# Rebuffering of the adaLN modulation weight loads: a split half-buffer for the Vector engine, two alternating buffers for the Scalar/GpSimd pair

A Trainium2 kernel in raw Bass, reviewed for correctness before it was run.

## The reference

~~~python
import math
import jax, jax.numpy as jnp
from jax import lax
import numpy as np
D_MODEL = 1024
BATCH = 1
SEQ = 512
DEPTH = 2
CHUNK = 64
N_A_LAYERS = DEPTH // 2
N_B_LAYERS = DEPTH - N_A_LAYERS
SSM_EXPAND = 2
SSM_D_INNER = SSM_EXPAND * D_MODEL
SSM_HEAD_DIM = 64
SSM_HEADS = SSM_D_INNER // SSM_HEAD_DIM
SSM_GROUPS = 4
SSM_STATE = 128
SSM_CONV = 4
SSM_GN = SSM_GROUPS * SSM_STATE
SSM_CONV_DIM = SSM_D_INNER + 2 * SSM_GN
SSM_IN_DIM = SSM_D_INNER + SSM_CONV_DIM + SSM_HEADS
ATTN_HEAD_DIM = 64
ATTN_HEADS = D_MODEL // ATTN_HEAD_DIM
Q_BLOCK = 128
N_EXPERTS = 64
TOP_K = 8
N_EXPERT_GROUPS = 8
TOPK_GROUPS = 4
EXPERT_DIM = D_MODEL // 8
SHARED_DIM = EXPERT_DIM
ROUTED_SCALE = 2.5
EXPERT_BLOCK = 8
DN_ALPHA = (2.0 * DEPTH) ** 0.25
DN_BETA = (8.0 * DEPTH) ** -0.25
LN_EPS = 1e-5
RMS_EPS = 1e-5
kernel_name = "yoco_mamba2_fox_moe_deepnorm_adaln"
F32 = jnp.float32
def layer_norm(x, g, b):
    xf = x.astype(F32)
    mu = jnp.mean(xf, axis=-1, keepdims=True)
    var = jnp.mean(jnp.square(xf - mu), axis=-1, keepdims=True)
    return ((xf - mu) * lax.rsqrt(var + LN_EPS)).astype(x.dtype) * g + b
def rms_norm(x, w):
    xf = x.astype(F32)
    return (xf * lax.rsqrt(jnp.mean(xf * xf, axis=-1, keepdims=True) + RMS_EPS)).astype(x.dtype) * w
def modulate(x, shift, scale):
    return x * (1 + scale[:, None, :]) + shift[:, None, :]
def causal_depthwise_conv(u, w, b):
    ch = u.shape[-1]
    y = lax.conv_general_dilated(
        u, w[:, None, :].astype(u.dtype), window_strides=(1,),
        padding=[(SSM_CONV - 1, 0)], dimension_numbers=('NWC', 'WIO', 'NWC'),
        feature_group_count=ch)
    return y + b
def ssd_chunked_scan(xs, dt, A, Bm, Cm):
    bsz, L, H, P = xs.shape
    G, N = SSM_GROUPS, SSM_STATE
    R = H // G
    nc = L // CHUNK
    xdt = (xs.astype(F32) * dt[..., None]).reshape(bsz, nc, CHUNK, G, R, P)
    dA = (dt * A).reshape(bsz, nc, CHUNK, G, R)
    Bc = Bm.astype(F32).reshape(bsz, nc, CHUNK, G, N)
    Cc = Cm.astype(F32).reshape(bsz, nc, CHUNK, G, N)
    causal = jnp.tril(jnp.ones((CHUNK, CHUNK), dtype=bool))
    def step(state, inp):
        xdt_c, dA_c, B_c, C_c = inp
        acum = jnp.cumsum(dA_c, axis=1)
        seg = acum[:, :, None] - acum[:, None, :]
        decay = jnp.exp(jnp.where(causal[None, :, :, None, None], seg, -jnp.inf))
        cb = jnp.einsum('blgn,bsgn->blsg', C_c, B_c)
        y_diag = jnp.einsum('blsg,blsgr,bsgrp->blgrp', cb, decay, xdt_c)
        y_off = jnp.einsum('blgn,bgrpn,blgr->blgrp', C_c, state, jnp.exp(acum))
        to_end = jnp.exp(acum[:, -1:] - acum)
        new_state = (state * jnp.exp(acum[:, -1])[..., None, None]
                     + jnp.einsum('bsgn,bsgr,bsgrp->bgrpn', B_c, to_end, xdt_c))
        return new_state, y_diag + y_off
    init = jnp.zeros((bsz, G, R, P, N), F32)
    seq_first = lambda a: jnp.moveaxis(a, 1, 0)
    _, ys = lax.scan(step, init, (seq_first(xdt), seq_first(dA), seq_first(Bc), seq_first(Cc)))
    return jnp.moveaxis(ys, 0, 1).reshape(bsz, L, H, P).astype(xs.dtype)
def mamba2_mixer(h, w_in, conv_w, conv_b, dt_bias, a_log, d_skip, norm_w, w_out):
    bsz, L, _ = h.shape
    proj = h @ w_in
    z = proj[..., :SSM_D_INNER]
    xbc = proj[..., SSM_D_INNER:SSM_D_INNER + SSM_CONV_DIM]
    dt_raw = proj[..., SSM_D_INNER + SSM_CONV_DIM:]
    xbc = jax.nn.silu(causal_depthwise_conv(xbc, conv_w, conv_b))
    xs = xbc[..., :SSM_D_INNER].reshape(bsz, L, SSM_HEADS, SSM_HEAD_DIM)
    Bm = xbc[..., SSM_D_INNER:SSM_D_INNER + SSM_GN].reshape(bsz, L, SSM_GROUPS, SSM_STATE)
    Cm = xbc[..., SSM_D_INNER + SSM_GN:].reshape(bsz, L, SSM_GROUPS, SSM_STATE)
    dt = jax.nn.softplus((dt_raw + dt_bias).astype(F32))
    A = -jnp.exp(a_log.astype(F32))
    y = ssd_chunked_scan(xs, dt, A, Bm, Cm)
    y = y + d_skip[:, None] * xs
    y = y.reshape(bsz, L, SSM_D_INNER) * jax.nn.silu(z)
    y = rms_norm(y, norm_w)
    return y @ w_out
def shared_kv(x_a, cond, kv_ada_w, kv_ada_b, kv_w, kv_fb):
    bsz, L, _ = x_a.shape
    shift, scale = jnp.split(cond @ kv_ada_w + kv_ada_b, 2, axis=-1)
    u = modulate(x_a, shift, scale)
    proj = u @ kv_w
    k = proj[..., :D_MODEL].reshape(bsz, L, ATTN_HEADS, ATTN_HEAD_DIM)
    v = proj[..., D_MODEL:2 * D_MODEL].reshape(bsz, L, ATTN_HEADS, ATTN_HEAD_DIM)
    log_f = jax.nn.log_sigmoid((proj[..., 2 * D_MODEL:] + kv_fb).astype(F32))
    cum_f = jnp.cumsum(log_f, axis=1)
    return k, v, jnp.moveaxis(cum_f, 2, 1)
def forgetting_attention(h, w_q, w_o, k, v, cum_f):
    bsz, L, _ = h.shape
    q = (h @ w_q).reshape(bsz, L, ATTN_HEADS, ATTN_HEAD_DIM)
    scale = ATTN_HEAD_DIM ** -0.5
    outs = []
    for i in range(L // Q_BLOCK):
        q0, q1 = i * Q_BLOCK, (i + 1) * Q_BLOCK
        logits = jnp.einsum('bqhd,bkhd->bhqk', q[:, q0:q1], k[:, :q1]).astype(F32) * scale
        logits = logits + cum_f[:, :, q0:q1, None] - cum_f[:, :, None, :q1]
        mask = (q0 + jnp.arange(Q_BLOCK))[:, None] >= jnp.arange(q1)[None, :]
        logits = jnp.where(mask, logits, -jnp.inf)
        p = jax.nn.softmax(logits, axis=-1).astype(v.dtype)
        outs.append(jnp.einsum('bhqk,bkhd->bqhd', p, v[:, :q1]))
    o = jnp.concatenate(outs, axis=1).reshape(bsz, L, D_MODEL)
    return o @ w_o
def moe_ffn(h, w_router, router_bias, w1, w3, w2, ws1, ws3, ws2):
    bsz, L, dm = h.shape
    t = h.reshape(-1, dm)
    T = t.shape[0]
    scores = jax.nn.sigmoid((t @ w_router).astype(F32))
    sel = scores + router_bias.astype(F32)
    grp = sel.reshape(T, N_EXPERT_GROUPS, N_EXPERTS // N_EXPERT_GROUPS)
    grp_score = jnp.sum(lax.top_k(grp, 2)[0], axis=-1)
    _, gidx = lax.top_k(grp_score, TOPK_GROUPS)
    gmask = jnp.sum(jax.nn.one_hot(gidx, N_EXPERT_GROUPS, dtype=F32), axis=1)
    emask = jnp.repeat(gmask, N_EXPERTS // N_EXPERT_GROUPS, axis=1) > 0
    _, eidx = lax.top_k(jnp.where(emask, sel, -jnp.inf), TOP_K)
    wsel = jnp.take_along_axis(scores, eidx, axis=1)
    wsel = wsel / jnp.sum(wsel, axis=-1, keepdims=True) * ROUTED_SCALE
    gate = jnp.einsum('tk,tke->te', wsel, jax.nn.one_hot(eidx, N_EXPERTS, dtype=F32)).astype(h.dtype)
    out = (jax.nn.silu(t @ ws1) * (t @ ws3)) @ ws2
    for e0 in range(0, N_EXPERTS, EXPERT_BLOCK):
        sl = slice(e0, e0 + EXPERT_BLOCK)
        a = jax.nn.silu(jnp.einsum('td,edf->tef', t, w1[sl])) * jnp.einsum('td,edf->tef', t, w3[sl])
        out = out + jnp.einsum('tef,efd->td', a * gate[:, sl, None], w2[sl])
    return out.reshape(bsz, L, dm)
def setup_inputs(seed: int = 0) -> dict:
    key = jax.random.key(seed)
    ks = iter(jax.random.split(key, 48))
    D = D_MODEL
    fan = D ** -0.5
    def nrm(shape, scale):
        return jax.random.normal(next(ks), shape, F32) * scale
    x = nrm((BATCH, SEQ, D), 1.0)
    c = nrm((BATCH, D), 1.0)
    ada_w = nrm((DEPTH, D, 6 * D), 0.2 * fan)
    ada_b = nrm((DEPTH, 6 * D), 0.02)
    ln1_g = 1.0 + nrm((DEPTH, D), 0.05)
    ln1_b = nrm((DEPTH, D), 0.02)
    ln2_g = 1.0 + nrm((DEPTH, D), 0.05)
    ln2_b = nrm((DEPTH, D), 0.02)
    ssm_w_in = nrm((N_A_LAYERS, D, SSM_IN_DIM), fan)
    ssm_conv_w = nrm((N_A_LAYERS, SSM_CONV, SSM_CONV_DIM), SSM_CONV ** -0.5)
    ssm_conv_b = nrm((N_A_LAYERS, SSM_CONV_DIM), 0.02)
    dt0 = jnp.exp(jax.random.uniform(next(ks), (N_A_LAYERS, SSM_HEADS), F32,
                                     minval=math.log(1e-3), maxval=math.log(1e-1)))
    ssm_dt_bias = dt0 + jnp.log(-jnp.expm1(-dt0))
    ssm_a_log = jnp.log(jax.random.uniform(next(ks), (N_A_LAYERS, SSM_HEADS), F32, minval=1.0, maxval=16.0))
    ssm_d = 1.0 + nrm((N_A_LAYERS, SSM_HEADS), 0.1)
    ssm_norm_w = 1.0 + nrm((N_A_LAYERS, SSM_D_INNER), 0.05)
    ssm_w_out = nrm((N_A_LAYERS, SSM_D_INNER, D), SSM_D_INNER ** -0.5 * DN_BETA)
    kv_ada_w = nrm((D, 2 * D), 0.2 * fan)
    kv_ada_b = nrm((2 * D,), 0.02)
    kv_w = jnp.concatenate([nrm((D, D), fan), nrm((D, D), fan * DN_BETA),
                            nrm((D, ATTN_HEADS), fan)], axis=-1)
    kv_fb = jax.random.uniform(next(ks), (ATTN_HEADS,), F32, minval=1.0, maxval=5.0)
    attn_w_q = nrm((N_B_LAYERS, D, D), fan)
    attn_w_o = nrm((N_B_LAYERS, D, D), fan * DN_BETA)
    moe_w_router = nrm((DEPTH, D, N_EXPERTS), fan)
    moe_bias = nrm((DEPTH, N_EXPERTS), 0.01)
    moe_w1 = nrm((DEPTH, N_EXPERTS, D, EXPERT_DIM), fan)
    moe_w3 = nrm((DEPTH, N_EXPERTS, D, EXPERT_DIM), fan)
    moe_w2 = nrm((DEPTH, N_EXPERTS, EXPERT_DIM, D), EXPERT_DIM ** -0.5 * DN_BETA)
    moe_ws1 = nrm((DEPTH, D, SHARED_DIM), fan)
    moe_ws3 = nrm((DEPTH, D, SHARED_DIM), fan)
    moe_ws2 = nrm((DEPTH, SHARED_DIM, D), SHARED_DIM ** -0.5 * DN_BETA)
    return {"x": x, "c": c, "ada_w": ada_w, "ada_b": ada_b,
            "ln1_g": ln1_g, "ln1_b": ln1_b, "ln2_g": ln2_g, "ln2_b": ln2_b,
            "ssm_w_in": ssm_w_in, "ssm_conv_w": ssm_conv_w, "ssm_conv_b": ssm_conv_b,
            "ssm_dt_bias": ssm_dt_bias, "ssm_a_log": ssm_a_log, "ssm_d": ssm_d,
            "ssm_norm_w": ssm_norm_w, "ssm_w_out": ssm_w_out,
            "kv_ada_w": kv_ada_w, "kv_ada_b": kv_ada_b, "kv_w": kv_w, "kv_fb": kv_fb,
            "attn_w_q": attn_w_q, "attn_w_o": attn_w_o,
            "moe_w_router": moe_w_router, "moe_bias": moe_bias,
            "moe_w1": moe_w1, "moe_w3": moe_w3, "moe_w2": moe_w2,
            "moe_ws1": moe_ws1, "moe_ws3": moe_ws3, "moe_ws2": moe_ws2}
def reference(x, c, ada_w, ada_b, ln1_g, ln1_b, ln2_g, ln2_b,
              ssm_w_in, ssm_conv_w, ssm_conv_b, ssm_dt_bias, ssm_a_log, ssm_d,
              ssm_norm_w, ssm_w_out, kv_ada_w, kv_ada_b, kv_w, kv_fb,
              attn_w_q, attn_w_o, moe_w_router, moe_bias,
              moe_w1, moe_w3, moe_w2, moe_ws1, moe_ws3, moe_ws2):
    cond = jax.nn.silu(c)
    k_sh = v_sh = cf_sh = None
    for layer in range(DEPTH):
        mod = cond @ ada_w[layer] + ada_b[layer]
        shift1, scale1, gate1, shift2, scale2, gate2 = jnp.split(mod, 6, axis=-1)
        h = modulate(x, shift1, scale1)
        if layer < N_A_LAYERS:
            a = layer
            y = mamba2_mixer(h, ssm_w_in[a], ssm_conv_w[a], ssm_conv_b[a], ssm_dt_bias[a],
                             ssm_a_log[a], ssm_d[a], ssm_norm_w[a], ssm_w_out[a])
        else:
            b = layer - N_A_LAYERS
            y = forgetting_attention(h, attn_w_q[b], attn_w_o[b], k_sh, v_sh, cf_sh)
        x = layer_norm(DN_ALPHA * x + (1 + gate1[:, None, :]) * y, ln1_g[layer], ln1_b[layer])
        h = modulate(x, shift2, scale2)
        y = moe_ffn(h, moe_w_router[layer], moe_bias[layer], moe_w1[layer], moe_w3[layer],
                    moe_w2[layer], moe_ws1[layer], moe_ws3[layer], moe_ws2[layer])
        x = layer_norm(DN_ALPHA * x + (1 + gate2[:, None, :]) * y, ln2_g[layer], ln2_b[layer])
        if layer == N_A_LAYERS - 1:
            k_sh, v_sh, cf_sh = shared_kv(x, cond, kv_ada_w, kv_ada_b, kv_w, kv_fb)
    return x
_drawn_inputs = setup_inputs
def setup_inputs(seed=0):
    import zlib
    import numpy as np
    out = dict(_drawn_inputs(seed))
    spreads = {}
    factors = {'kv_ada_b': 4.597}
    for name, (base, spread) in spreads.items():
        noise = np.random.default_rng([zlib.crc32(name.encode()), seed]).standard_normal(out[name].shape)
        drawn = base * np.exp(spread * noise) if base else spread * noise
        out[name] = __import__('jax').numpy.asarray(drawn.astype(out[name].dtype))
    for name, factor in factors.items():
        out[name] = (out[name] * factor).astype(out[name].dtype)
    return out
~~~

## The kernel before

This version passed the check below.

Parts that the change does not touch are left out, as marked.

~~~python
from contextlib import ExitStack
import concourse.bass as bass
from concourse import mybir
F32 = mybir.dt.float32
BF16 = mybir.dt.bfloat16
I32 = mybir.dt.int32
ALU = mybir.AluOpType
ACT = mybir.ActivationFunctionType
AX = mybir.AxisListType.X
P = 128
D = 1024
S = 512
T = S // P
KC = D // P
DI = 2048
HEADS = 32
HD = 64
GROUPS = 4
NST = 128
GH = HEADS // GROUPS
GW = GH * HD
GN = GROUPS * NST
CONV = 4
XBC = DI + 2 * GN
XT = DI // P
CT = XBC // P
AH = 16
E = 64
EG = 8
EPG = E // EG
TOPG = 4
TOPK = 8
F = D // 8
ROUTED_SCALE = 2.5
ALPHA = 4.0 ** 0.25
EPS = 1e-5
ASCALE = HD ** -0.5
BIG = 1.0e30
RING = 3
SLOTS = 8
NOWHERE = 2 * S * TOPK
def trunk(nc, x, c, ada_w, ada_b, ln1_g, ln1_b, ln2_g, ln2_b, ssm_w_in, ssm_conv_w, ssm_conv_b,
          ssm_dt_bias, ssm_a_log, ssm_d, ssm_norm_w, ssm_w_out, kv_ada_w, kv_ada_b, kv_w, kv_fb,
          attn_w_q, attn_w_o, moe_w_router, moe_bias, moe_w1, moe_w3, moe_w2, moe_ws1, moe_ws3,
          moe_ws2, out, phases=4, cap=P):
    ctx = ExitStack()
    with ctx:
        def sb(name, shape, dt=F32):
            return ctx.enter_context(nc.sbuf_tensor(name, shape, dt))
        def sem(name):
            return ctx.enter_context(nc.semaphore(name))
        KB = 256
        arena = sb("arena", [P, 191 * KB])
        def view(kb, *dims):
            n = 1
            for d in dims:
                n *= d
            v = arena[:, int(kb * KB):int(kb * KB) + n]
            names = "abcd"[:len(dims)]
            if len(dims) == 1:
                return v
            return v.rearrange(f"p ({' '.join(names)}) -> p {' '.join(names)}",
                               **dict(zip(names[1:], dims[1:])))
        X = view(0, T, D)
        HT = view(16, KC, S)
        ring = [view(143 + 16 * r, KC, 512) for r in range(RING)]
        exp_w = [view(95 + 12 * r, 3, 1024) for r in range(SLOTS)]
        xbcT = view(32, CT, S)
        zs = view(80, T, DI)
        ada_w_in = [view(80 + 16 * i, KC, 512) for i in range(2)]
        ada_acc = [view(116 + 2 * i, 512) for i in range(2)]
        conv_acc = [view(112 + 2 * i, S) for i in range(2)]
        xdt = [view(112 + 2 * i, GW) for i in range(2)]
        xsD = [view(116 + 2 * i, GW) for i in range(2)]
        xdte = [view(120 + 2 * i, GW) for i in range(2)]
        decay = [view(124 + 2 * i, 4 * P) for i in range(2)]
        mixm = [view(128 + 2 * i, 4 * P) for i in range(2)]
        stepm = [view(132 + 0.5 * i, P) for i in range(8)]
        Btok = [view(136 + 0.5 * i, P) for i in range(2)]
        CBm = [view(137 + 0.5 * i, P) for i in range(2)]
        state = view(16, GROUPS, GW)
        yg = [view(24 + 2 * i, GW) for i in range(2)]
        yoff = [view(28 + 2 * i, GW) for i in range(2)]
        sq_out = zs
        kT = view(32, KC, S)
        vtok = view(48, T, D)
        qT = view(64, KC, S)
        otok = view(80, T, D)
# ... lines 89 to 97 left out
        SH = view(48, T, D)
# ... lines 99 to 115 left out
        def view_b(kb, *dims):
            v = view(kb, dims[0] * dims[1] // 2).bitcast(BF16)
            return v.rearrange("p (a b) -> p a b", b=dims[1])
        mask_b = view_b(73, T, E)
        onehot = [view_b(73.5 + i, T, P) for i in range(2)]
# ... lines 121 to 129 left out
        bcs = sb("bcs", [P, 240])
        condT = sb("condT", [P, KC])
        mod = sb("mod", [P, 112])
        wdt = view(139, KC, HEADS)
# ... lines 134 to 160 left out
        V = sb("V", [P, T, E, 3], BF16)
# ... lines 162 to 169 left out
        psum = ctx.enter_context(nc.psum_tensor("psum", [P, 8, 512], F32))
        rows_dram = nc.dram_tensor("h2_rows", [S, D], F32, kind="Internal").ap()
        part_dram = nc.dram_tensor("expert_rows", [S * TOPK, D], F32, kind="Internal").ap()
        c_col = cols[:, 0, 0:8]
        modb = cols[:, 0, 8:120]
        convw = cols[:, 1, 0:CONV * CT].rearrange("p (k j) -> p k j", k=CONV)
        convb = cols[:, 1, CONV * CT:CONV * CT + CT]
        normw = cols[:, 2, 0:XT]
        dtb_bc, alog_bc, dsk_bc, fb_bc = bcs[:, 0:32], bcs[:, 32:64], bcs[:, 64:96], bcs[:, 96:112]
        rb_bc = [bcs[:, 112:176], bcs[:, 176:240]]
        MODC = {(l, v): 48 * l + 8 * v for l in range(2) for v in range(6)}
        MODC[("kv", 0)], MODC[("kv", 1)] = 96, 104
        SHIFT1, SCALE1, GATE1, SHIFT2, SCALE2, GATE2 = range(6)
        filled = [sem(f"filled{b}") for b in range(8)]
        drained = [sem(f"drained{b}") for b in range(8)]
        ring_in = [sem(f"ring_in{r}") for r in range(RING)]
        exp_in = [sem(f"exp_in{r}") for r in range(SLOTS)]
        rows_in_sem = sem("rows_in")
        small_in = sem("small_in")
        ada_in = [sem(f"ada_in{i}") for i in range(2)]
        ada_scaled = sem("ada_scaled")
        ada_summed = [sem(f"ada_summed{i}") for i in range(2)]
        x_in = sem("x_in")
        consts = sem("consts")
        act_step = sem("act_step")
        dve_step = sem("dve_step")
        pool_step = sem("pool_step")
        vec_cols = sem("vec_cols")
        cond_ready = sem("cond_ready")
        acc_ready = sem("acc_ready")
        conv_done = sem("conv_done")
        soft_act = sem("soft_act")
        soft_dve = sem("soft_dve")
        dA_ready = sem("dA_ready")
        exps_ready = sem("exps_ready")
        stepm_ready = sem("stepm_ready")
        xdt_ready = sem("xdt_ready")
        xdte_ready = sem("xdte_ready")
# ... lines 208 to 247 left out
        MARK = {}
        PART = ([], [])
        def until_filled(eng, key):
            b, n = MARK[key]
            eng.wait_ge(filled[b], n)
            return psum[:, b, :]
        def until_drained(eng, key):
            b, n = MARK[key]
            eng.wait_ge(drained[b], n)
        MORE = S // P - 1
# ... lines 258 to 264 left out
        items = []
        def cols_of(w, n0, n=512):
            return w.rearrange("(k p) n -> p k n", p=P)[:, :, n0:n0 + n]
        w_in = ssm_w_in[0]
        for n, blk in enumerate([4, 5, 0, 1, 2, 3, "z0", "z1", "z2", "z3"]):
# ... lines 270 to 278 left out
        ADA_FIRST, ADA_BESIDE = 4, 4
        def ada_beside(n, half):
            at = ADA_FIRST + ADA_BESIDE * n + 2 * half
            return range(at, at + 2)
# ... lines 283 to 289 left out
        CONSTS = 10
        ROWS = 7 * 16
        SMALL = 9 * 16
        TILES = [slice(P * t, P * t + P) for t in range(T)]
        NQ = T * GROUPS
        NG = E // SLOTS
# ... lines 296 to 302 left out
        def _(pe):
# ... lines 304 to 321 left out
            def ada(a):
                l, blk = ada_blocks[a]
                b = 4 + a % 2
                pe.wait_ge(ada_summed[a % 2], a // 2 + 1)
                ps = claim(b)
                for j in range(4):
# ... lines 328 to 458 left out
            NQ = T * GROUPS
# ... lines 460 to 484 left out
            def experts(l):
# ... lines 486 to 492 left out
                for t in range(T):
                    turned(("h2T", l), t)
                pe.wait_ge(wr_in, 16 * l) if l else None
                ps = claim(6)
                for t in range(T):
# ... lines 498 to 582 left out
                NG = E // SLOTS
# ... lines 584 to 627 left out
            def attention():
# ... lines 629 to 729 left out
                NU = AH * T
# ... lines 731 to 759 left out
        def _(act):
            def move(key, dst, func=ACT.Copy, **kw):
                ps = until_filled(act, key)
                act.activation(dst, ps, func, **kw).then_inc(drained[MARK[key][0]], 1)
            def move_turned(name, half, dst):
                for t in range(T):
                    ps = until_filled(act, (name, t, half))
                    act.activation(dst[:, 4 * half:4 * half + 4, TILES[t]], ps.rearrange("p (a b) -> p a b", a=4),
                                   ACT.Copy).then_inc(drained[MARK[(name, t, half)][0]], 1)
            def move_modulated(name, half, dst, scale, shift):
                for t in range(T):
                    ps = until_filled(act, (name, t, half))
                    for j in range(4):
                        k = 4 * half + j
                        ins = act.activation(dst[:, k, TILES[t]], ps[:, P * j:P * j + P], ACT.Identity,
                                             scale=mod[:, scale + k:scale + k + 1], bias=mod[:, shift + k:shift + k + 1])
                    ins.then_inc(drained[MARK[(name, t, half)][0]], 1)
            def until_mod(l, v):
                until_drained(act, ("mod", l, (8 * v) // 4))
                until_drained(act, ("mod", l, (8 * v) // 4 + 1))
            def move_spread(name, dst):
                for half in range(2):
                    move((name, half), dst[:, 512 * half:512 * half + 512])
            soft = [0]
            def softplus_act(x, n, x_done):
                x_done()
                act.activation(sp[0][:, 0:n], x, ACT.Abs).then_inc(soft_act, 1)
                soft[0] += 1
                act.wait_ge(soft_act, soft[0])
                act.activation(sp[0][:, 0:n], sp[0][:, 0:n], ACT.Exp, scale=-1.0).then_inc(soft_act, 1)
                soft[0] += 1
            def softplus_ln(n, m):
                act.wait_ge(soft_dve, m)
                act.activation(sp[2][:, 0:n], sp[1][:, 0:n], ACT.Ln).then_inc(soft_act, 1)
                soft[0] += 1
            def ada_scale(a):
                act.wait_ge(ada_in[1], 16 * (a // 2 + 1))
                for k in range(KC):
                    ins = act.activation(ada_w_in[1][:, k, :], ada_w_in[1][:, k, :], ACT.Copy, scale=condT[:, k:k + 1])
                ins.then_inc(ada_scaled, 1)
            until_drained(act, "vecs")
            act.activation(condT[:, :], c_col, ACT.Silu).then_inc(cond_ready, 1)
            act.wait_ge(cond_ready, 1)
            for a in range(1, ADA_FIRST, 2):
                ada_scale(a)
            for v in (SHIFT1, SCALE1):
                until_mod(0, v)
            move_modulated("hT0", 0, HT, MODC[(0, SCALE1)], MODC[(0, SHIFT1)])
            act.wait_ge(small_in, SMALL)
            act.activation(negA[:, :], alog_bc, ACT.Exp).then_inc(soft_act, 1)
            soft[0] += 1
            softplus_act(dtx[:, :, :].rearrange("p a b -> p (a b)"), P, lambda: until_drained(act, "dt"))
            softplus_ln(P, 1)
            waiting = []
            def finish_conv():
                if waiting:
                    j, n = waiting.pop()
# ... lines 817 to 819 left out
            for key in stream_order():
                if key[0] == "xbc":
                    for j in range(4 * key[1], 4 * key[1] + 4):
                        if n % 2 == 0:
                            ada_scale(ada_beside(n // 4, n % 4 // 2)[1])
                        ps = until_filled(act, ("xbc", j))
                        if n >= 2:
                            act.wait_ge(conv_done, n - 1)
                        act.activation(conv_acc[n % 2], ps, ACT.Identity, scale=convw[:, CONV - 1, j:j + 1],
                                       bias=convb[:, j:j + 1]).then_inc(acc_ready, 1)
                        finish_conv()
                        waiting.append((j, n))
                        n += 1
                elif key[0] == "z":
                    finish_conv()
                    if key[1] == 0:
                        for i in range(2):
                            act.wait_ge(ada_summed[i], len(ada_blocks) // 2)
                    for t in range(T):
                        move(("z", key[1], t), zs[:, t, 512 * key[1]:512 * key[1] + 512], ACT.Silu)
# ... lines 840 to 858 left out
            def move_y(ch):
                for g in range(2):
                    ps = until_filled(act, ("yT", ch, g))
                    for j in range(4):
                        k = 4 * g + j
                        ins = act.activation(xbcT[:, k, TILES[ch]], ps[:, P * j:P * j + P], ACT.Copy,
                                             scale=normw[:, k:k + 1])
                    ins.then_inc(drained[MARK[("yT", ch, g)][0]], 1)
            scan_exps(0)
# ... lines 868 to 883 left out
            def experts(l):
# ... lines 885 to 896 left out
                def rows_in(g, u):
                    act.wait_ge(filled[0], base[0] + SLOTS * g + u + 1)
                    act.activation(xeT[u % 2][:, 0:4, :], psum[:, 0, :].rearrange("p (a b) -> p a b", a=4),
                                   ACT.Copy).then_inc(drained[0], 1)
                def gelu(g, u):
                    b = 1 + u % 2
                    act.wait_ge(filled[b], base[b] + 4 * g + u // 2 + 1)
                    act.activation(s1[u % 2], psum[:, b, 0:P], ACT.Silu).then_inc(drained[b], 1)
                def rows_out(g, u, first=False):
                    act.wait_ge(filled[3], base[3] + SLOTS * g + u + 1)
                    if not (first and u < 2 and l == 0):
                        act.wait_ge(y_out[u % 2], 16 * (4 * g + u // 2) + 16 * (E // 2) * l)
                    act.activation(yrow[u % 2][:, 0:512], psum[:, 3, :], ACT.Copy).then_inc(drained[3], 1)
                def group(g, first=False, last=False):
                    for u in range(SLOTS):
# ... lines 912 to 924 left out
                def more_blocks():
                    done = more[l]
                    def unit(i):
                        act.wait_ge(done["turned"], i + 1)
                        act.activation(xeT[0][:, 0:4, :], psum[:, 0, :].rearrange("p (a b) -> p a b", a=4),
                                       ACT.Copy).then_inc(done["moved"], 1)
                        act.wait_ge(done["up"], i + 1)
                        act.activation(s1[0], psum[:, 2, 0:P], ACT.Silu).then_inc(done["silu"], 1)
                        act.wait_ge(done["down"], i + 1)
                        act.activation(yrow[0][:, 0:512], psum[:, 4, :], ACT.Copy).then_inc(done["yrow"], 1)
                    for b in range(MORE):
                        with act.Fori(0, E) as e:
# ... lines 937 to 939 left out
            def attention():
                move_spread(("g1", 1), g1bc)
                for v in (0, 1):
                    until_mod("kv", v)
                move_modulated("uT", 0, HT, MODC[("kv", 1)], MODC[("kv", 0)])
                softplus_act(dts[:, 0:2, :].rearrange("p a b -> p (a b)"), T * AH, lambda: act.wait_ge(soft_dve, 9))
                for j in range(0, KC, 2):
# ... lines 947 to 958 left out
                def scaled(n):
# ... lines 960 to 962 left out
                    ps = until_filled(act, ("qk", n))
                    act.activation(logit[n % 3][:, 0:P * (i + 1)], ps[:, 0:P * (i + 1)], ACT.Identity, scale=ASCALE,
                                   bias=cumf[:, i, h:h + 1]).then_inc(drained[MARK[("qk", n)][0]], 1)
                def soften(n):
# ... lines 967 to 975 left out
                NU = AH * T
# ... lines 977 to 991 left out
        def _(dve):
# ... lines 993 to 1000 left out
                dve.tensor_copy(dst, ps).then_inc(drained[MARK[key][0]], 1)
            def move_turned(name, half, dst):
                for t in range(T):
                    ps = until_filled(dve, (name, t, half))
                    dve.tensor_copy(dst[:, 4 * half:4 * half + 4, TILES[t]],
                                    ps.rearrange("p (a b) -> p a b", a=4)).then_inc(drained[MARK[(name, t, half)][0]], 1)
            def move_modulated(name, half, dst, scale, shift):
                for t in range(T):
                    ps = until_filled(dve, (name, t, half))
                    for j in range(4):
                        k = 4 * half + j
                        ins = dve.tensor_scalar(dst[:, k, TILES[t]], ps[:, P * j:P * j + P],
                                                mod[:, scale + k:scale + k + 1], mod[:, shift + k:shift + k + 1],
                                                ALU.mult, ALU.add)
                    ins.then_inc(drained[MARK[(name, t, half)][0]], 1)
            def ada_sum(a):
                if a >= 2:
                    until_filled(dve, ("mod",) + ada_blocks[a - 2])
                dve.wait_ge(ada_in[0], 16 * (a // 2 + 1))
                step(dve.tensor_scalar(ada_acc[0], ada_w_in[0][:, 0, :], condT[:, 0:1], None, ALU.mult))
                for k in range(1, KC):
                    settle()
                    ins = dve.scalar_tensor_tensor(ada_acc[0], ada_w_in[0][:, k, :], condT[:, k:k + 1], ada_acc[0],
                                                   ALU.mult, ALU.add)
                    if k < KC - 1:
                        step(ins)
                ins.then_inc(ada_summed[0], 1)
            def ada(l, blk):
                ps = until_filled(dve, ("mod", l, blk))
                at = {0: 0, 1: 48, "kv": 96}[l] + 4 * blk
                add1 = 1.0 if (blk // 2 in (1, 2, 4, 5)) else 0.0
                dve.scalar_tensor_tensor(mod[:, at:at + 4], ps[:, 0:4], add1, modb[:, at:at + 4], ALU.add,
                                         ALU.add).then_inc(drained[MARK[("mod", l, blk)][0]], 1)
            def until_mod(l, v):
                until_drained(dve, ("mod", l, 2 * v))
                until_drained(dve, ("mod", l, 2 * v + 1))
            def diagonals(l, v, dst):
                until_mod(l, v)
                for k in range(KC):
                    col = MODC[(l, v)] + k
                    ins = dve.tensor_scalar(dst[:, k, :], ident[:, :], mod[:, col:col + 1], None, ALU.mult)
                ins.then_inc(diag_ready, 1)
            def soft(ins):
# ... lines 1044 to 1046 left out
            def softplus(x, out, n, act0):
                t_, u_, l_, m_ = (sp[i][:, 0:n] for i in range(4))
                dve.wait_ge(soft_act, act0 + 2)
                soft(dve.tensor_scalar(u_, t_, 1.0, None, ALU.add))
                dve.wait_ge(soft_act, act0 + 3)
                def then(ins):
                    soft(ins)
                    dve.wait_ge(soft_dve, softs[0])
                then(dve.tensor_scalar(u_, u_, -1.0, None, ALU.add))
                then(dve.tensor_scalar(m_, u_, 0.0, None, ALU.is_equal))
                then(dve.tensor_tensor(u_, u_, m_, ALU.add))
                then(dve.tensor_tensor(l_, l_, m_, ALU.add))
# ... lines 1059 to 1068 left out
            dve.wait_ge(cond_ready, 1)
            for a in range(0, ADA_FIRST, 2):
                ada_sum(a)
                for i in (a, a + 1):
                    ada(*ada_blocks[i])
            until_mod(0, SHIFT1)
            until_mod(0, SCALE1)
# ... lines 1076 to 1081 left out
            softplus(dtx[:, :, :].rearrange("p a b -> p (a b)"), dts[:, :, :].rearrange("p a b -> p (a b)"), P, 1)
            step(dve.tensor_scalar(negA[:, :], negA[:, :], -1.0, None, ALU.mult))
            settle()
            dve.tensor_tensor(dA[:, :, :], dts[:, :, :], negA[:, :].unsqueeze(1).to_broadcast([P, T, HEADS]),
                              ALU.mult).then_inc(dA_ready, 1)
            n = 0
            for key in stream_order():
                if key[0] == "xbc":
                    for j in range(4 * key[1], 4 * key[1] + 4):
                        if n % 2 == 0:
                            ada_sum(ada_beside(n // 4, n % 4 // 2)[0])
                        ps = until_filled(dve, ("xbc", j))
                        dve.wait_ge(acc_ready, n + 1)
# ... lines 1095 to 1191 left out
            def layer_norm(k, R, lnrow):
# ... lines 1193 to 1201 left out
                settle()
                dve.tensor_scalar(sd[:, :], mv[:, :, 1], EPS, None, ALU.add).then_inc(var_ready, 1)
                dve.wait_ge(sd_ready, k + 2)
                step(dve.reciprocal(rstd[:, :], sd[:, :]))
# ... lines 1206 to 1213 left out
            def experts(l):
# ... lines 1215 to 1345 left out
                def more_blocks():
                    done = more[l]
                    own = [0]
                    def unit(b, e):
                        i = E * b + e
                        OWN = 3
# ... lines 1352 to 1361 left out
                        own_step(dve.tensor_reduce(destf[:, 0:1], psum[:, 6, 0:3], AX, ALU.add), 3)
                        dve.tensor_scalar(idx[0][:, 0:1], destf[:, 0:1], float(NOWHERE), None, ALU.add).then_inc(done["idx"], 1)
                        dve.wait_ge(done["idx"], 2 * i + 1)
                        dve.tensor_scalar(idx[0][:, 1:2], idx[0][:, 0:1], 3, None, ALU.logical_shift_right).then_inc(done["idx"], 1)
                        dve.wait_ge(done["turned"], i + 1)
                        dve.tensor_copy(xeT[0][:, 4:8, :], psum[:, 1, :].rearrange("p (a b) -> p a b", a=4)
# ... lines 1368 to 1397 left out
            def attention():
# ... lines 1399 to 1410 left out
                softplus(x2, logf[:, :, :].rearrange("p a b -> p (a b)"), T * AH, 4)
                dve.tensor_scalar(logf[:, :, :], logf[:, :, :], -1.0, None, ALU.mult).then_inc(logf_ready, 1)
                for j in range(1, KC, 2):
                    move(("kT", j), kT[:, j, :])
# ... lines 1415 to 1424 left out
                def maximum(n):
# ... lines 1426 to 1433 left out
                    if i == T - 1:
                        ins.then_inc(drained[MARK[("ncf", h)][0]], 1)
                        until_drained(dve, ("ncf", h))
                    else:
                        step(ins)
                        settle()
                    dve.tensor_scalar(mx[:, 4 + n % 4:5 + n % 4], mx[:, n % 4:n % 4 + 1], -1.0, None, ALU.mult).then_inc(max_ready, 1)
                def move_probs(n):
                    h, i = divmod(n, T)
# ... lines 1443 to 1453 left out
                NU = AH * T
# ... lines 1455 to 1472 left out
        def _(pool):
# ... lines 1474 to 1491 left out
            pool.iota(V[:, :, :, 0], [[0, T], [0, E]], base=0, channel_multiplier=TOPK,
                      allow_small_or_imprecise_dtypes=True).then_inc(consts, 1)
            pool.iota(V[:, :, :, 1], [[P * TOPK, T], [0, E]], base=-NOWHERE, channel_multiplier=0,
                      allow_small_or_imprecise_dtypes=True).then_inc(consts, 1)
            settle()
            pool.affine_select(out=ident[:, :], in_=ident[:, :], compare_op=ALU.not_equal, fill=1.0, base=0,
                               pattern=[[-1, P]], channel_multiplier=1).then_inc(consts, 1)
            pool.affine_select(out=upper[:, :], in_=upper[:, :], compare_op=ALU.is_ge, fill=0.0, base=0,
                               pattern=[[1, P]], channel_multiplier=-1).then_inc(consts, 1)
            pool.affine_select(out=after[:, :], in_=after[:, :], compare_op=ALU.is_gt, fill=0.0, base=0,
                               pattern=[[-1, P]], channel_multiplier=1).then_inc(consts, 1)
            pool.affine_select(out=before_b[:, :], in_=before_b[:, :], compare_op=ALU.is_gt, fill=0.0, base=0,
                               pattern=[[1, P]], channel_multiplier=-1).then_inc(consts, 1)
            pool.affine_select(out=low8[:, :, :], in_=low8[:, :, :], compare_op=ALU.is_gt, fill=0.0, base=0,
                               pattern=[[1, EG], [-1, EG]], channel_multiplier=0).then_inc(consts, 1)
            pool.wait_ge(consts, CONSTS)
            for a in range(1, len(ada_blocks), 2):
                pool.wait_ge(ada_scaled, a // 2 + 1)
                w = ada_w_in[1]
                for n in (4, 2):
                    step(pool.tensor_tensor(w[:, 0:n, :], w[:, 0:n, :], w[:, n:2 * n, :], ALU.add))
                    settle()
                if a >= 2:
                    until_filled(pool, ("mod",) + ada_blocks[a - 2])
                pool.tensor_tensor(ada_acc[1], w[:, 0, :], w[:, 1, :], ALU.add).then_inc(ada_summed[1], 1)
            pool.wait_ge(dA_ready, 1)
            def segments(q):
                ch, g = divmod(q, GROUPS)
                for half in range(2):
                    if q:
                        until_filled(pool, ("seg", q - 1, half))
                    for j in range(4):
                        h = GH * g + 4 * half + j
                        ins = pool.tensor_scalar(stepm[4 * half + j], after[:, :], dA[:, ch, h:h + 1], 1.0, ALU.mult, ALU.mult)
                    ins.then_inc(stepm_ready, 1)
            def heads(v):
                return v.rearrange("p (h d) -> p h d", h=GH)
            def bch(v):
                return v.unsqueeze(2).to_broadcast([P, GH, HD])
            def scan_pool(q):
                ch, g = divmod(q, GROUPS)
# ... lines 1533 to 1561 left out
            def experts(l):
# ... lines 1563 to 1576 left out
                def carrier(n):
                    return pool.tensor_tensor(passed[:, n:n + 1], ones[:, 0:1], ones[:, 1:2], ALU.mult)
                def fetch(g, u, first=False):
                    if not first:
# ... lines 1581 to 1586 left out
                    carrier(SLOTS)
                    pool.indirect_dma_start(out=xg[u % 4], out_offset=None, in_=rows_dram,
                                            in_offset=bass.IndirectOffsetOnAxis(ap=idx[u][:, 1:2], axis=0),
                                            bounds_check=last_row, oob_is_err=False).then_inc(xg_in[u % 4], 16)
                def send(g, u):
# ... lines 1592 to 1594 left out
                    pool.indirect_dma_start(out=part_dram,
                                            out_offset=bass.IndirectOffsetOnAxis(ap=idx[u][:, 0:1], axis=0),
                                            in_=yrow[u % 2], in_offset=None,
                                            bounds_check=last_part, oob_is_err=False).then_inc(y_out[u % 2], 16)
                AHEAD = 3
                def group(g, first=False, last=False):
                    for u in range(SLOTS):
                        v = u + AHEAD
                        if v < SLOTS:
                            fetch(g, v, first)
                        elif not last:
                            fetch(g + 1, v - SLOTS)
                        send(g, u)
# ... lines 1608 to 1615 left out
                def more_blocks():
                    done = more[l]
                    def unit(i):
                        pool.wait_ge(done["idx"], 2 * i + 2)
                        carrier(SLOTS + 1).then_inc(done["carried"], 1)
                        pool.indirect_dma_start(out=xg[0], out_offset=None, in_=rows_dram,
                                                in_offset=bass.IndirectOffsetOnAxis(ap=idx[0][:, 1:2], axis=0),
                                                bounds_check=last_row, oob_is_err=False).then_inc(done["rows"], 16)
# ... lines 1624 to 1626 left out
                        pool.indirect_dma_start(out=part_dram,
                                                out_offset=bass.IndirectOffsetOnAxis(ap=idx[0][:, 0:1], axis=0),
                                                in_=yrow[0], in_offset=None,
                                                bounds_check=last_part, oob_is_err=False).then_inc(done["sent"], 16)
                    for b in range(MORE):
# ... lines 1632 to 1635 left out
            def attention():
                NU = AH * T
                for n in range(NU):
                    h, i = divmod(n, T)
                    until_drained(pool, ("qk", n))
                    d = logit[n % 3][:, P * i:P * i + P]
                    pool.affine_select(out=d, in_=d, compare_op=ALU.is_ge, fill=-BIG, base=0, pattern=[[-1, P]],
                                       channel_multiplier=1).then_inc(masked, 1)
                layer_norm(2, lnrow_mix)
            if phases >= 2:
                experts(0)
            if phases >= 3:
                attention()
            if phases >= 4:
                experts(1)
        @block.sync
        def _(sp_):
            def as_rows(v, n):
                return v.rearrange("(n p) -> n p", p=P)
            def load(dst, src, done=small_in):
                sp_.dma_start(dst, src).then_inc(done, 16)
            def load_ada(a):
                l, blk = ada_blocks[a]
                if a >= 2:
                    sp_.wait_ge(ada_summed[a % 2], a // 2)
                w = kv_ada_w if l == "kv" else ada_w[l]
                sp_.dma_start(ada_w_in[a % 2], cols_of(w, 512 * blk)).then_inc(ada_in[a % 2], 16)
            for dst, src in ((rows[0:8, 0, :], as_rows(c[0], 8)),
                             (rows[8:56, 0, :], as_rows(ada_b[0], 48)),
                             (rows[56:104, 0, :], as_rows(ada_b[1], 48)),
                             (rows[104:120, 0, :], as_rows(kv_ada_b, 16)),
                             (rows[0:CONV * CT, 1, :], ssm_conv_w[0].rearrange("k (n p) -> (k n) p", p=P)),
                             (rows[CONV * CT:CONV * CT + CT, 1, :], as_rows(ssm_conv_b[0], CT)),
                             (rows[0:XT, 2, :], as_rows(ssm_norm_w[0], XT))):
                load(dst, src, rows_in_sem)
            for a in range(2):
                load_ada(a)
            for t in range(T):
                sp_.dma_start(X[:, t, :], x[0, TILES[t], :]).then_inc(x_in, 16)
            at = 0
            for v in (ssm_dt_bias[0], ssm_a_log[0], ssm_d[0], kv_fb, moe_bias[0], moe_bias[1]):
                n = v.shape[0]
                load(bcs[:, at:at + n], v.partition_broadcast(P))
                at += n
            load(wdt[:, :, :], ssm_w_in[0].rearrange("(k p) n -> p k n", p=P)[:, :, DI + XBC:DI + XBC + HEADS])
            load(wf[:, :, :], kv_w.rearrange("(k p) n -> p k n", p=P)[:, :, 2 * D:2 * D + AH])
            load(wr[:, :, :], moe_w_router[0].rearrange("(k p) n -> p k n", p=P))
            for a in range(2, ADA_FIRST):
                load_ada(a)
            def stream(i):
                if i >= RING:
                    b, n = MARK[("item", i - RING)]
                    sp_.wait_ge(filled[b], n)
                sp_.dma_start(ring[i % RING], items[i][1]).then_inc(ring_in[i % RING], 16)
            for i in range(2):
                stream(i)
            for n in range(CT // 4):
                for half in range(2):
                    for a in ada_beside(n, half):
                        load_ada(a)
                stream(n + 2)
            for i in range(CT // 4 + 2, n_items0):
                stream(i)
            def ln_rows(k, dst, g, b):
                sp_.dma_start(dst[0], g.partition_broadcast(P)).then_inc(lnrow_in, 16)
                sp_.dma_start(dst[1], b.partition_broadcast(P)).then_inc(lnrow_in, 16)
            def experts(l):
                b, n = MARK[("mix", l, 1, T - 1)]
                sp_.wait_ge(filled[b], n)
                sp_.dma_start(shw[:, 0, :].rearrange("p (k f) -> p k f", k=KC),
                              moe_ws1[l].rearrange("(k p) f -> p k f", p=P)).then_inc(shw_in, 16)
                sp_.dma_start(shw[:, 1, :].rearrange("p (k f) -> p k f", k=KC),
                              moe_ws3[l].rearrange("(k p) f -> p k f", p=P)).then_inc(shw_in, 16)
                sp_.dma_start(shw[:, 2, :], moe_ws2[l]).then_inc(shw_in, 16)
                def fetch(i, u):
                    for n, w in enumerate((moe_w1, moe_w3)):
                        src = w[l][bass.ds(i, 1), :, :] if not isinstance(i, int) else w[l][i:i + 1, :, :]
                        sp_.dma_start(exp_w[u][:, n, :].rearrange("p (k f) -> p k f", k=KC),
                                      src.rearrange("o (k p) f -> p (o k) f", p=P)).then_inc(exp_in[u], 16)
                    src = moe_w2[l][bass.ds(i, 1), :, :] if not isinstance(i, int) else moe_w2[l][i:i + 1, :, :]
                    sp_.dma_start(exp_w[u][:, 2, :], src.rearrange("o f d -> f (o d)")).then_inc(exp_in[u], 16)
                base = MARK[("loop", l)]
# ... lines 1718 to 1755 left out
            if phases >= 3:
                until_filled(sp_, "wr0")
                sp_.dma_start(wr[:, :, :], moe_w_router[1].rearrange("(k p) n -> p k n", p=P)).then_inc(wr_in, 16)
                for i in range(n_items0, n_items1):
                    if i < n_items0 + RING:
                        sp_.dma_start(ring[i % RING], items[i][1]).then_inc(ring_in[i % RING], 16)
                    else:
                        stream(i)
                until_filled(sp_, ("mix", 1, 0, 0))
# ... lines 1765 to 1771 left out
_INS = ["x", "c", "ada_w", "ada_b", "ln1_g", "ln1_b", "ln2_g", "ln2_b", "ssm_w_in", "ssm_conv_w", "ssm_conv_b",
        "ssm_dt_bias", "ssm_a_log", "ssm_d", "ssm_norm_w", "ssm_w_out", "kv_ada_w", "kv_ada_b", "kv_w", "kv_fb",
        "attn_w_q", "attn_w_o", "moe_w_router", "moe_bias", "moe_w1", "moe_w3", "moe_w2", "moe_ws1", "moe_ws3",
        "moe_ws2"]
_OUTS = [((1, 512, 1024), "float32")]
def kernel(**inputs):
# ... lines 1778 to 1783 left out
    for name in _INS:
        a = _np.ascontiguousarray(inputs[name])
        arrays[f"in_{name}_dram"] = a
        args.append(nc.dram_tensor(f"in_{name}_dram", a.shape, _mybir.dt.from_np(a.dtype), kind="ExternalInput").ap())
    for i, (shape, dtype) in enumerate(_OUTS):
        dt = _mybir.dt.from_np(_np.dtype(dtype))
        args.append(nc.dram_tensor(f"out_{i}_dram", shape, dt, kind="ExternalOutput").ap())
# ... lines 1791 to 1795 left out
~~~

## The change

The modulation weights arrive in 28 blocks: the Vector engine sums the even ones, and the Scalar engine scales the odd ones for GpSimd to sum. The change lets the next load overlap the current sum. The Vector engine's buffer moves to the 120 KiB mark and is loaded in two halves, the first refilled once `ada_half` says its four rows are consumed. The odd blocks alternate between two buffers at 80 and 96 KiB, so a block can land while the previous one is still being scaled and added.

~~~diff
--- before.py
+++ after.py
@@ -66,9 +66,10 @@
         ring = [view(143 + 16 * r, KC, 512) for r in range(RING)]
         exp_w = [view(95 + 12 * r, 3, 1024) for r in range(SLOTS)]
         xbcT = view(32, CT, S)
         zs = view(80, T, DI)
-        ada_w_in = [view(80 + 16 * i, KC, 512) for i in range(2)]
+        ada_dve = view(120, KC, 512)
+        ada_pool = [view(80 + 16 * i, KC, 512) for i in range(2)]
         ada_acc = [view(116 + 2 * i, 512) for i in range(2)]
         conv_acc = [view(112 + 2 * i, S) for i in range(2)]
         xdt = [view(112 + 2 * i, GW) for i in range(2)]
         xsD = [view(116 + 2 * i, GW) for i in range(2)]
@@ -185,9 +186,11 @@
         ring_in = [sem(f"ring_in{r}") for r in range(RING)]
         exp_in = [sem(f"exp_in{r}") for r in range(SLOTS)]
         rows_in_sem = sem("rows_in")
         small_in = sem("small_in")
-        ada_in = [sem(f"ada_in{i}") for i in range(2)]
+        ada_dve_in = [sem(f"ada_dve_in{i}") for i in range(2)]
+        ada_half = sem("ada_half")
+        ada_pool_in = [sem(f"ada_pool_in{i}") for i in range(2)]
         ada_scaled = sem("ada_scaled")
         ada_summed = [sem(f"ada_summed{i}") for i in range(2)]
         x_in = sem("x_in")
         consts = sem("consts")
@@ -792,11 +795,12 @@
                 act.wait_ge(soft_dve, m)
                 act.activation(sp[2][:, 0:n], sp[1][:, 0:n], ACT.Ln).then_inc(soft_act, 1)
                 soft[0] += 1
             def ada_scale(a):
-                act.wait_ge(ada_in[1], 16 * (a // 2 + 1))
+                w = ada_pool[a // 2 % 2]
+                act.wait_ge(ada_pool_in[a // 2 % 2], 16 * (a // 4 + 1))
                 for k in range(KC):
-                    ins = act.activation(ada_w_in[1][:, k, :], ada_w_in[1][:, k, :], ACT.Copy, scale=condT[:, k:k + 1])
+                    ins = act.activation(w[:, k, :], w[:, k, :], ACT.Copy, scale=condT[:, k:k + 1])
                 ins.then_inc(ada_scaled, 1)
             until_drained(act, "vecs")
             act.activation(condT[:, :], c_col, ACT.Silu).then_inc(cond_ready, 1)
             act.wait_ge(cond_ready, 1)
@@ -1015,15 +1019,21 @@
                     ins.then_inc(drained[MARK[(name, t, half)][0]], 1)
             def ada_sum(a):
                 if a >= 2:
                     until_filled(dve, ("mod",) + ada_blocks[a - 2])
-                dve.wait_ge(ada_in[0], 16 * (a // 2 + 1))
-                step(dve.tensor_scalar(ada_acc[0], ada_w_in[0][:, 0, :], condT[:, 0:1], None, ALU.mult))
+                dve.wait_ge(ada_dve_in[0], 16 * (a // 2 + 1))
+                step(dve.tensor_scalar(ada_acc[0], ada_dve[:, 0, :], condT[:, 0:1], None, ALU.mult))
                 for k in range(1, KC):
-                    settle()
-                    ins = dve.scalar_tensor_tensor(ada_acc[0], ada_w_in[0][:, k, :], condT[:, k:k + 1], ada_acc[0],
+                    if k == KC // 2:
+                        dve.wait_ge(ada_half, a // 2 + 1)
+                        dve.wait_ge(ada_dve_in[1], 16 * (a // 2 + 1))
+                    else:
+                        settle()
+                    ins = dve.scalar_tensor_tensor(ada_acc[0], ada_dve[:, k, :], condT[:, k:k + 1], ada_acc[0],
                                                    ALU.mult, ALU.add)
-                    if k < KC - 1:
+                    if k == KC // 2 - 1:
+                        ins.then_inc(ada_half, 1)
+                    elif k < KC - 1:
                         step(ins)
                 ins.then_inc(ada_summed[0], 1)
             def ada(l, blk):
                 ps = until_filled(dve, ("mod", l, blk))
@@ -1506,9 +1516,9 @@
                                pattern=[[1, EG], [-1, EG]], channel_multiplier=0).then_inc(consts, 1)
             pool.wait_ge(consts, CONSTS)
             for a in range(1, len(ada_blocks), 2):
                 pool.wait_ge(ada_scaled, a // 2 + 1)
-                w = ada_w_in[1]
+                w = ada_pool[a // 2 % 2]
                 for n in (4, 2):
                     step(pool.tensor_tensor(w[:, 0:n, :], w[:, 0:n, :], w[:, n:2 * n, :], ALU.add))
                     settle()
                 if a >= 2:
@@ -1653,24 +1663,32 @@
             def as_rows(v, n):
                 return v.rearrange("(n p) -> n p", p=P)
             def load(dst, src, done=small_in):
                 sp_.dma_start(dst, src).then_inc(done, 16)
+            def ada_cols(a):
+                l, blk = ada_blocks[a]
+                return cols_of(kv_ada_w if l == "kv" else ada_w[l], 512 * blk)
             def load_ada(a):
-                l, blk = ada_blocks[a]
-                if a >= 2:
-                    sp_.wait_ge(ada_summed[a % 2], a // 2)
-                w = kv_ada_w if l == "kv" else ada_w[l]
-                sp_.dma_start(ada_w_in[a % 2], cols_of(w, 512 * blk)).then_inc(ada_in[a % 2], 16)
+                half = KC // 2
+                if a:
+                    sp_.wait_ge(ada_half, a // 2)
+                sp_.dma_start(ada_dve[:, 0:half, :], ada_cols(a)[:, 0:half, :]).then_inc(ada_dve_in[0], 16)
+                if a >= 4:
+                    sp_.wait_ge(ada_summed[1], a // 2 - 1)
+                n = a // 2 % 2
+                sp_.dma_start(ada_pool[n], ada_cols(a + 1)).then_inc(ada_pool_in[n], 16)
+                if a:
+                    sp_.wait_ge(ada_summed[0], a // 2)
+                sp_.dma_start(ada_dve[:, half:KC, :], ada_cols(a)[:, half:KC, :]).then_inc(ada_dve_in[1], 16)
             for dst, src in ((rows[0:8, 0, :], as_rows(c[0], 8)),
                              (rows[8:56, 0, :], as_rows(ada_b[0], 48)),
                              (rows[56:104, 0, :], as_rows(ada_b[1], 48)),
                              (rows[104:120, 0, :], as_rows(kv_ada_b, 16)),
                              (rows[0:CONV * CT, 1, :], ssm_conv_w[0].rearrange("k (n p) -> (k n) p", p=P)),
                              (rows[CONV * CT:CONV * CT + CT, 1, :], as_rows(ssm_conv_b[0], CT)),
                              (rows[0:XT, 2, :], as_rows(ssm_norm_w[0], XT))):
                 load(dst, src, rows_in_sem)
-            for a in range(2):
-                load_ada(a)
+            load_ada(0)
             for t in range(T):
                 sp_.dma_start(X[:, t, :], x[0, TILES[t], :]).then_inc(x_in, 16)
             at = 0
             for v in (ssm_dt_bias[0], ssm_a_log[0], ssm_d[0], kv_fb, moe_bias[0], moe_bias[1]):
@@ -1679,10 +1697,9 @@
                 at += n
             load(wdt[:, :, :], ssm_w_in[0].rearrange("(k p) n -> p k n", p=P)[:, :, DI + XBC:DI + XBC + HEADS])
             load(wf[:, :, :], kv_w.rearrange("(k p) n -> p k n", p=P)[:, :, 2 * D:2 * D + AH])
             load(wr[:, :, :], moe_w_router[0].rearrange("(k p) n -> p k n", p=P))
-            for a in range(2, ADA_FIRST):
-                load_ada(a)
+            load_ada(2)
             def stream(i):
                 if i >= RING:
                     b, n = MARK[("item", i - RING)]
                     sp_.wait_ge(filled[b], n)
@@ -1690,10 +1707,9 @@
             for i in range(2):
                 stream(i)
             for n in range(CT // 4):
                 for half in range(2):
-                    for a in ada_beside(n, half):
-                        load_ada(a)
+                    load_ada(ada_beside(n, half)[0])
                 stream(n + 2)
             for i in range(CT // 4 + 2, n_items0):
                 stream(i)
             def ln_rows(k, dst, g, b):
~~~

## The check

The check is the build for the chip, then a run in the instruction-level simulator with its race detector on. The run must end, and the outputs must be finite and agree with the reference within bounds. The ways it can end:

A. it passes
B. a data race: two accesses to the same memory (SBUF, PSUM or DRAM) that nothing orders, a PSUM bank conflict among them
C. a semaphore race: a wait that different increments can meet, or an increment or clear that is not ordered with a wait and can change what the wait sees
D. deadlock or hang: instructions wait on each other for ever, whether the build finds the cycle, the simulator stops, or the run times out
E. NaN or inf turns up in an output or on the way
F. wrong values: finite, but they differ from the reference by more than the check allows
G. a read of memory that was never written or still holds another tile's data, or an access out of bounds
H. the build refuses the kernel: no space, an operand or instruction that the hardware rules do not allow, or a check of the builder such as low-precision accumulation
I. the chip stops the program with an error

## The review, before the run

**Counts.** There are 12 + 12 + 4 = 28 blocks, so `load_ada` runs for a = 0, 2, …, 26.

- `ada_dve_in[0]` and `ada_dve_in[1]` each get 14 × 16. The waits are `16 * (a // 2 + 1)`, which ends at 14 × 16. Safe.
- `ada_pool_in[n]` gets seven loads per slot. For a = 27 the Scalar engine uses slot 13 % 2 = 1 and waits for 16 × 7. For a = 25 it uses slot 0 and waits for 16 × 7. Safe.
- No two loads on one semaphore are in flight together. Each reissue follows `ada_half`, `ada_summed[0]` or `ada_summed[1]`, which imply the previous load was consumed.

**Reuse inside the new buffers.**

- The first half of `ada_dve` is refilled after `ada_half >= a // 2`. Row k = 3 of sum a − 2 raises it, and rows 0 to 2 have settled by then. Safe.
- The second half is refilled after `ada_summed[0] >= a // 2`. Safe.
- `ada_pool[n]` was last used by block a − 3. That block's sum is number a/2 − 1 on `ada_summed[1]`, exactly the wait written. Safe.
- The accumulator chain holds. At k = 4 the wait on `ada_half` replaces `settle()`, and row 3 raises `ada_half` in place of `step`.

**Progress.** `load_ada(6)` needs sum 4, which runs at convolution tile 0 with ring items 0 and 1 already issued. `load_ada(26)` needs sum 24 at tile 20, which uses item 5, already streamed. The old code had the same dependence on `ada_summed[0]`. No cycle was found.

**Overlaps with other views.**

- `ada_pool` covers 80 to 112 KiB, as the old pair did. The Scalar engine still waits for both `ada_summed` to reach 14 before writing `zs`. Safe.
- `ada_dve` is new at 120 to 136 KiB. The scan scratch lives there: `xdte` at 120, `decay` at 124, `mixm` at 128, and `stepm` at 132 to 136.
- `decay` appears to be written by the Scalar engine's scan exponentials, after the z blocks and so after `ada_summed[0] >= 14`.
- `mixm` and `xdte` seem to follow Vector work of the scan.

**Least trusted place: `stepm`.** Rows k = 6 and 7 of `ada_dve` occupy elements 33792 to 34816. `stepm[0..7]` starts at 132 × 256 = 33792 and ends at 34816, so the overlap is exact.

GpSimd writes `stepm` in `segments(0)`. After its block loop the only visible wait is `pool.wait_ge(dA_ready, 1)`, raised before the convolution starts. Inside `segments` the wait is guarded by `if q:`, so q = 0 has none.

What GpSimd has seen by then can be traced:

- `ada_scaled >= 14` follows the Scalar engine at tile 22. That engine has waited only for `conv_done >= 20`, at tile 21. The Vector engine runs `ada_sum(26)` at its own tile 22, later.
- `until_filled(pool, ("mod",) + ada_blocks[25])` puts GpSimd after PE's block 25, hence after Vector sum 24, not 26.
- The load of block 27 is issued before the second-half load of block 26 and carries a different semaphore.

So two accesses are unordered with GpSimd's first write of `stepm`: the DMA that fills rows 4 to 7 for block 26, and the Vector engine's reads of rows 6 and 7. In the old layout nothing in this phase used 132 to 136 KiB, so no wait was needed, and the diff adds none.

From q = 1 on, the wait on PE's "seg" result covers it, since PE has by then consumed sum 26.

By rough timing GpSimd arrives several microseconds later, after scaling and three adds. The numbers would probably be right, but a detector that follows semaphores should report it. The one escape is a wait in the omitted lines before the first `segments(0)` call. `stepm` was free memory before, so there is little reason for one.

**Numerics, shapes, dtypes.** The order of additions is unchanged, and the half slices match on both sides of each DMA. Nothing is read unwritten.

A 0.19, B 0.74, C 0.02, D 0.02, E 0.005, F 0.01, G 0.005, H 0.01, I 0.00

Forecast: B.

## The result

The version failed with a data race.

~~~text
RaceCondition: Single-core race (core 0)
WRITE(arena) without proper synchronization with prior op READ(arena) which is DVE instruction #234, but this WRITE is only synchronized with DVE instructions through #222.
Prior Instruction I-8405 : DVE TensorScalarPtr wait:S[dve_step]>=129 out=[dt.float32@arena_set+29696:[[48896, 128], [1, 512]]] in=[dt.float32@arena_set+33792:[[48896, 128], [1, 512]], dt.float32@condT_set+6:[[8, 128], [1, 1]], dt.float32@arena_set+29696:[[48896, 128], [1, 512]]] op0=AluOpType.mult reverse0=False op1=AluOpType.add reverse1=False apply_transpose=False is_tensor_scalar_addr=False is_scalar_tensor_tensor=True is_tensor_tensor_scan=False negate_second_output=False  update:S[dve_step]++1
Current Instruction I-12455 :  PL TensorScalarPtr wait:S[dA_ready]>=1 out=[dt.float32@arena_set+33792:[[48896, 128], [1, 128]]] in=[dt.float32@after_set:[[128, 128], [1, 128]], dt.float32@dA_set:[[128, 128], [1, 1]], 1] op0=AluOpType.mult reverse0=False op1=AluOpType.mult reverse1=False apply_transpose=False is_tensor_scalar_addr=False is_scalar_tensor_tensor=False is_tensor_tensor_scan=False negate_second_output=False 
~~~

## The repair

A later version passed the same check. Against the failing version:

~~~diff
--- before.py
+++ after.py
@@ -1519,18 +1519,19 @@
                 pool.wait_ge(ada_scaled, a // 2 + 1)
                 w = ada_pool[a // 2 % 2]
                 for n in (4, 2):
                     step(pool.tensor_tensor(w[:, 0:n, :], w[:, 0:n, :], w[:, n:2 * n, :], ALU.add))
                     settle()
                 if a >= 2:
                     until_filled(pool, ("mod",) + ada_blocks[a - 2])
                 pool.tensor_tensor(ada_acc[1], w[:, 0, :], w[:, 1, :], ALU.add).then_inc(ada_summed[1], 1)
             pool.wait_ge(dA_ready, 1)
+            pool.wait_ge(ada_summed[0], len(ada_blocks) // 2)
             def segments(q):
                 ch, g = divmod(q, GROUPS)
                 for half in range(2):
                     if q:
                         until_filled(pool, ("seg", q - 1, half))
                     for j in range(4):
                         h = GH * g + 4 * half + j
                         ins = pool.tensor_scalar(stepm[4 * half + j], after[:, :], dA[:, ch, h:h + 1], 1.0, ALU.mult, ALU.mult)
                     ins.then_inc(stepm_ready, 1)
~~~

## Why

**The fault.** The change moves the Vector engine's weight buffer onto memory that the scan uses later, and it adds no wait for GpSimd, which writes `stepm` there.

- `ada_dve = view(120, KC, 512)` starts at element 120 × 256 = 30720. Row k = 6 starts at 30720 + 6 × 512 = 33792, and row 7 ends at 34816.
- `stepm = [view(132 + 0.5 * i, P) for i in range(8)]` starts at 132 × 256 = 33792 and ends at 34816. The eight `stepm` tiles therefore cover exactly rows 6 and 7.

**Reading the message.** The prior instruction reads 512 elements at `arena_set+33792`, takes its scalar at `condT_set+6`, and writes `arena_set+29696`, which is `ada_acc[0]` (116 × 256). It is the k = 6 step of `ada_sum`.

The current instruction writes 128 elements at 33792 from `after` and offset 0 of `dA`. That is `stepm[0]` for ch = 0 and h = 0, so q = 0 and the first half. Its only wait is `dA_ready` at 1.

**Why nothing orders them.** `dA_ready` is raised once, before the Vector engine enters the convolution stream in which the last sums run. The wait inside `segments` stands under `if q:`, so the first trip has none.

What remains is the order GpSimd inherits from its own block loop. The last trip there, a = 27, waits for `ada_scaled` at 14 and for the "mod" result of block 25. On the Vector side that leads back past the sum of block 24 but not to the sum of block 26, which runs at tile n = 22 (4 + 4 × 5 + 2 × 1 = 26). The tool agrees: the write is ordered only through Vector instruction #222, and the read is #234.

The message does not name the block. That it is block 26, the last one the Vector engine sums, follows from the code.

The old buffers, `ada_w_in` at 80 to 112 KiB, did not touch `stepm`. For that reason the `dA_ready` wait was enough before.

**The repair.** One line is added, in front of the first `segments` call:

`pool.wait_ge(ada_summed[0], len(ada_blocks) // 2)`

With 28 blocks the value is 14. The k = 7 step of each sum raises `ada_summed[0]`, so 14 means that the last sum has finished. Step 7 follows step 6 through `settle()`, so the reported read is done. Step 4 waited for `ada_dve_in[1]` at 14 × 16, so the DMA into rows 4 to 7 has landed as well. No later `load_ada` refills the buffer.

This is a real cure: the wait makes the reuse follow the last access, whatever the timing. It closes no cycle, since the repaired version passed. The diff holds no unrelated line.

**Not settled.** The tool message shows one pair. Whether the tool would have reported the DMA write into rows 4 to 7 against `stepm` separately is not run. The other scan scratch under `ada_dve` (`xdte`, `decay`, `mixm`) needed no new wait beyond that one in the version that passed, but some of the lines that order it are left out. No run shows whether the values were wrong in the failing version.

## On a chip

It could do harm: if GpSimd reached `stepm` before the Vector engine had read rows 6 and 7, one modulation block would be wrong, and a late weight DMA would overwrite the segment operands, and nothing in the code shown would report either. The Trainium skill, page "Trainium Architecture — The Big Picture", says that engines run in parallel and synchronize only through semaphores; whether the timing would ever allow it was not run.

## The review in hindsight

The review was right in letter, buffer and instruction pair. The deciding step was laying `ada_dve` over the scan views ("the overlap is exact") and then asking what GpSimd had waited for before `segments(0)`: "the wait is guarded by `if q:`, so q = 0 has none". It then followed GpSimd's inherited order to the sum of block 24 but not 26, which fits the gap between #222 and #234.

One statement went slightly beyond the code shown. It says the Scalar engine "has waited only for `conv_done >= 20`", yet `finish_conv` also runs on that path and most of its body is left out, so it may wait for more. The conclusion does not depend on this, because the sum of block 26 comes later in any case.

The remark that GpSimd arrives "several microseconds later" is an unmeasured estimate, and the review rightly did not let it lower the forecast.

## What to carry to other kernels

When a buffer moves to a new address in a hand-placed arena, list every other view over the new byte range and find the first writer of each in the next phase. Check that this write is ordered after every read of the moved buffer and every DMA into it, by a wait of its own or by one that its engine inherits; a wait that sufficed for the old layout need not suffice for the new one. Look hardest at first trips whose wait sits under a guard such as `if q:`, since they rely on whatever the engine waited for before.
